# A change to a kernel

A Trainium2 kernel in raw Bass. Each change is traced through the code before it is run; then its result is given, and at the end why.

## The inputs

From the reference program:

~~~python
D_MODEL = 1024
BATCH = 1
SEQ = 128
DEPTH = 2
DEC_BATCH = 1
DEC_SEQ = 512
PAST_LEN = 128
GRID_W = 64
D_MIX = D_MODEL
D_ATTN = D_MIX // 2
D_CONV = D_MIX - D_ATTN
N_HEADS = 4
HEAD_DIM = D_ATTN // (2 * N_HEADS)
V_DIM = 2 * HEAD_DIM
CONV_W = 3
D_FF = 2816
ROPE_BASE = 10000.0
EPS = 1e-6
Q_BLOCK = 128
N_MOD = 6
D_IN = 3 * D_ATTN + 3 * D_CONV
SPLITS = (D_ATTN, 2 * D_ATTN, 3 * D_ATTN, 3 * D_ATTN + D_CONV, 3 * D_ATTN + 2 * D_CONV)
kernel_name = 'hybrid_diffattn_shortconv_dit_step'
_drawn_inputs = setup_inputs
def setup_inputs(seed: int = 0) -> dict:
    key = jax.random.key(seed)
    ks = jax.random.split(key, 24)
    f32 = jnp.float32
    nrm = lambda k, shape, s: jax.random.normal(k, shape, f32) * s
    return {
        'x_prompt': nrm(ks[0], (BATCH, SEQ, D_MODEL), 1.0),
        'x_sample': nrm(ks[1], (DEC_BATCH, DEC_SEQ, D_MODEL), 1.0),
        'cache_k': nrm(ks[2], (DEC_BATCH, DEPTH, PAST_LEN, N_HEADS, 2, HEAD_DIM), 1.0),
        'cache_v': nrm(ks[3], (DEC_BATCH, DEPTH, PAST_LEN, N_HEADS, V_DIM), 1.0),
        'c': nrm(ks[4], (DEC_BATCH, D_MODEL), 1.0),
        'c_ctx': nrm(ks[5], (D_MODEL,), 1.0),
        'w_mod': nrm(ks[6], (DEPTH, D_MODEL, N_MOD * D_MODEL), D_MODEL ** -0.5),
        'b_mod': nrm(ks[7], (DEPTH, N_MOD * D_MODEL), 0.02),
        'norm1_g': 1.0 + nrm(ks[8], (DEPTH, D_MODEL), 0.02),
        'w_in': nrm(ks[9], (DEPTH, D_MODEL, D_IN), D_MODEL ** -0.5),
        'q_norm_g': 1.0 + nrm(ks[10], (DEPTH, HEAD_DIM), 0.02),
        'k_norm_g': 1.0 + nrm(ks[11], (DEPTH, HEAD_DIM), 0.02),
        'lambda_q1': nrm(ks[12], (DEPTH, HEAD_DIM), 0.1),
        'lambda_k1': nrm(ks[13], (DEPTH, HEAD_DIM), 0.1),
        'lambda_q2': nrm(ks[14], (DEPTH, HEAD_DIM), 0.1),
        'lambda_k2': nrm(ks[15], (DEPTH, HEAD_DIM), 0.1),
        'subln_g': 1.0 + nrm(ks[16], (DEPTH, V_DIM), 0.02),
        'conv_w': nrm(ks[17], (DEPTH, CONV_W, D_CONV), CONV_W ** -0.5),
        'conv_norm_g': 1.0 + nrm(ks[18], (DEPTH, D_CONV), 0.02),
        'w_out': nrm(ks[19], (DEPTH, D_MIX, D_MODEL), D_MIX ** -0.5),
        'norm2_g': 1.0 + nrm(ks[20], (DEPTH, D_MODEL), 0.02),
        'w_up': nrm(ks[21], (DEPTH, D_MODEL, 2 * D_FF), D_MODEL ** -0.5),
        'ffn_conv_w': nrm(ks[22], (DEPTH, CONV_W, 2 * D_FF), CONV_W ** -0.5),
        'w_down': nrm(ks[23], (DEPTH, D_FF, D_MODEL), D_FF ** -0.5),
    }
def setup_inputs(seed=0):
    import zlib
    import numpy as np
    out = dict(_drawn_inputs(seed))
    spreads = {}
    factors = {'norm1_g': 2.932,
     'q_norm_g': 8.0,
     'lambda_q1': 3.171,
     'lambda_q2': 4.166,
     'lambda_k2': 5.615,
     'subln_g': 6.35,
     'conv_norm_g': 5.401,
     'norm2_g': 3.163}
    for name, (base, spread) in spreads.items():
        noise = np.random.default_rng([zlib.crc32(name.encode()), seed]).standard_normal(out[name].shape)
        drawn = base * np.exp(spread * noise) if base else spread * noise
        out[name] = __import__('jax').numpy.asarray(drawn.astype(out[name].dtype))
    for name, factor in factors.items():
        out[name] = (out[name] * factor).astype(out[name].dtype)
    return out
~~~

## The kernel

This version passes the check below. Parts that the changes do not touch are left out, as marked.

~~~python
import math
from contextlib import ExitStack
import concourse.bass as bass
import numpy as np
from concourse import mybir
F32 = mybir.dt.float32
F32R = mybir.dt.float32r
ALU = mybir.AluOpType
ACT = mybir.ActivationFunctionType
AX = mybir.AxisListType
ds = bass.ds
P = 128
# ... lines 13 to 23 left out
T = 644
# ... lines 25 to 27 left out
NT = len(TOK_TILES)
# ... lines 29 to 33 left out
B_SUM, C_SUM = 6, 400
# ... lines 35 to 46 left out
CHUNKS = [6, 6, 5, 5]
# ... lines 48 to 92 left out
def s_gates(c):
    return [g for g in range(CH0[c], CH0[c] + CHUNKS[c]) if g not in CLASSIC]
def bank_set(g):
    step = sum(len(s_gates(c)) - 1 for c in range(chunk_of(g)))
    return (step + g - s_gates(chunk_of(g))[0]) % 2
def down_banks(c, m):
    last = bank_set(s_gates(c)[-1])
    other = BANKS[1 - last][0:2]
    return [other, (2, 5), BANKS[last][0:2]][m % 3]
def a22_block(g):
    return 7 - (g - s_gates(chunk_of(g))[0]) % 2
def s1_block(g):
    return (8, 1)[(g - s_gates(chunk_of(g))[0]) % 2]
S_GATES = [g for g in range(N_GATE) if g not in CLASSIC]
def su(l, g):
    return S_LAYER * l + S_GATES.index(g)
def loaded(l, g, b):
    if b >= 6 or b == 1:
        return 16 * (sum(b in (a22_block(j), s1_block(j)) for j in S_GATES) * l
                     + sum(b in (a22_block(j), s1_block(j)) for j in S_GATES if j <= g))
    return 16 * (su(l, g) + 1)
def summed(l, g):
    return 16 * (su(l, g) + 1)
def dm(l, c, m):
    return 8 * (len(CHUNKS) * l + c) + m
def dq(l, c, q):
    return 2 * (len(CHUNKS) * l + c) + q // 2
V_BMOD, V_N1, V_N2, V_CONV, V_CNG, V_SUB, V_FFN = 0, 48, 56, 64, 76, 80, 128
V_FT = 2 * FF // P
V_N = V_FFN + 3 * V_FT
ROUNDS = NH * NT
HALVES = 24
N_SMALL = 8
N_ROWS = 10
# ... lines 127 to 133 stand in the diff
    return 2 if l is not None and h == GAP_A[l] + 1 else MOD_BANK
def sum_bank(l, h):
    return 4 if l and h == 1 else mod_bank(l, h)
LAM_INIT = [0.8 - 0.6 * math.exp(-0.3 * i) for i in range(DEPTH)]
def hybrid_step(nc, x_prompt, x_sample, cache_k, cache_v, c_sample, c_ctx, w_mod, b_mod, norm1_g, w_in, q_norm_g,
                k_norm_g, lambda_q1, lambda_k1, lambda_q2, lambda_k2, subln_g, conv_w, conv_norm_g, w_out,
                norm2_g, w_up, ffn_conv_w, w_down, ident_in, rope_in, y_prompt, y_sample, new_k, new_v):
    ctx = ExitStack()
    with ctx:
        def sb(name, shape, dt=F32, scope=None):
            return (scope or ctx).enter_context(nc.sbuf_tensor(name, shape, dt))
        def sem(name):
            return ctx.enter_context(nc.semaphore(name))
        x = sb("x", [P, KT, T])
        raw_all = sb("raw_all", [P, 9 * BLK])
        early = ExitStack()
        pre_w = sb("pre_w", [P, MOD_PRE // 2, SLOT], scope=early)
        early.close()
        w_hi = sb("w_hi", [P, 2, SLOT], F32R)
        w_lo = sb("w_lo", [P, 2, SLOT], F32R)
        rms5 = sb("rms5", [P, NT])
        rms5b = sb("rms5b", [P, NT])
        ssq = sb("ssq", [P, T])
        sq = sb("sq", [P, T])
        diag = sq
        tmp = sb("tmp", [P, 2, T])
        ident = sb("ident", [P, P])
        ones = sb("ones", [P, P])
        junk = sb("junk", [P, VD])
        rope = sb("rope", [P, 2, 4, HD])
        vecs = sb("vecs", [P, DEPTH, V_N])
        modv = sb("modv", [P, NMOD, KT, 2])
        gain = sb("gain", [P, KT, 2])
        cT = sb("cT", [P, KT, QUAD])
# ... lines 168 to 247 left out
        ps = ctx.enter_context(nc.psum_tensor("ps", [P, 8, 512], F32))
# ... lines 249 to 281 left out
        sum_ready = sem("sum_ready")
# ... lines 283 to 288 left out
        conv_full, cg_read, xb_read = sem("conv_full"), sem("cg_read"), sem("xb_read")
# ... lines 290 to 292 left out
        orms_ready, on_ready, oT_full, oT_hi, oT_read, mix_ready = (
            sem(s) for s in ("orms_ready", "on_ready", "oT_full", "oT_hi", "oT_read", "mix_ready"))
# ... lines 295 to 330 left out
        def _(sp):
# ... lines 332 to 367 left out
            for l in range(DEPTH):
# ... lines 369 to 485 left out
                def down_block(c, q):
                    last = s_gates(c)[-1]
                    if q == 0:
                        sp.wait_ge(up_lo[1], su(l, last) + 1)
                        for b in (2, 4):
                            sp.wait_ge(sum_full[b], summed(l, last))
                        sp.wait_ge(sum5_ready, su(l, last) + 1)
                    elif q == 1:
                        sp.wait_ge(up_lo[3], su(l, last) + 1)
# ... lines 495 to 517 left out
        def _(pool):
# ... lines 519 to 532 left out
            for l in range(DEPTH):
# ... lines 534 to 545 left out
                def add_block(dst, src, which):
                    pool.dma_start(raw_f[:, BLK * dst:BLK * (dst + 1)], raw_f[:, BLK * src:BLK * (src + 1)],
                                   accum_op=ALU.add).then_inc(sum_full[which], 16)
# ... lines 549 to 557 left out
                for k in range(POOL_FULL, KT):
                    pool.wait_ge(xr_ready, KT * l + k + 1)
                    part = hfull[:, k, C_PROMPT:C_PROMPT + SEQ]
                    nc.gpsimd.tensor_scalar(part, part, gain[:, k, 0:1], modv[:, 3, k, 0:1], ALU.mult, ALU.add
                                            ).then_inc(hp_ready, 1)
                first_sum(FIRST)
                for g in S_GATES:
# ... lines 565 to 573 left out
                    nc.gpsimd.tensor_tensor(b5, b5, b2, ALU.add).then_inc(sum5_ready, 1)
# ... lines 575 to 587 left out
        def _(pe):
# ... lines 589 to 598 left out
            def mod_sum(l, h, u, b):
                if b in homes:
                    buf, full = homes[b]
                    pe.wait_ge(full, pair_landed(l, h))
                    wu = buf[:, u, :].rearrange("p (t n) -> p t n", n=UC)
                    if b != "x" and u == 0:
                        pe.wait_ge(mod_ready, MOD_LAYER_G * l + h + MOD_PRE_G)
                elif b == "q":
                    pe.wait_ge(modq_full[2 * h + u], 16 * (l + 1))
                    wu = mod_q[:, 2 * h + u, :].rearrange("p (t n) -> p t n", n=UC)
                    if u == 0 and not (l and h):
                        pe.wait_ge(mod_ready, MOD_LAYER_G * l + h + MOD_PRE_G)
                else:
                    if h and u == 0:
                        pe.wait_ge(mod_ready, h)
                    pe.wait_ge(pre_full[h + 4 * u], 32)
                    wu = pre_unit(h + 4 * u).rearrange("p (t n) -> p t n", n=UC)
                for part in range(2):
                    for q in range(4):
                        k = 4 * part + q
                        ins = mm(ps[QUAD * q:QUAD * (q + 1), sum_bank(l, h), u * UC:(u + 1) * UC], cT[:, k, :],
                                 wu[:, k, :], start=part == 0, stop=part == 1)
                ins.then_inc(mod_used, 1)
            def mod_turn(l, h):
                if l is None:
                    pe.wait_ge(row_read, h + 1)
                else:
                    pe.wait_ge(row_read, MOD_LAYER_G * l + h + (MOD_PRE_G + 1))
                if l and h == 1:
                    pe.wait_ge(mod_ready, MOD_LAYER_G * l + MOD_PRE_G + 1)
                for t in range(4):
                    ins = nc.tensor.transpose(ps[:, mod_bank(l, h), t * P:(t + 1) * P],
                                              mod_row[:, t * P:(t + 1) * P], ident[:, :])
                ins.then_inc(modT_full, 1)
# ... lines 633 to 638 stand in the diff
                        pe.wait_ge(sq_ready, 16 * l + KT * (1 + which // 2))
                    for t in range(NT):
                        c0 = C_SUM + NT * last + t
                        ins = mm(ps[:, B_SUM, c0:c0 + 1], part[:, TOK_TILES[t]:TOK_TILES[t] + P], ones[:, 0:1],
                                 start=True, stop=True)
                ins.then_inc(stat_full, 1)
            def spread(l, which, t0=0, t1=NT):
                for t, off, n, h, p0 in TILE_CUTS:
                    if not t0 <= t < t1:
                        continue
                    if off == 0:
                        pe.wait_ge(diag_ready, 3 * NT * l + (NT * which + t + 1))
                    ins = mm(ps[:, B_RMS[which][h], p0:p0 + n], ones[:, :], diag[:, t * P + off:t * P + off + n],
                             start=True, stop=True)
                    if off + n == P:
                        ins.then_inc(rb_full, 1)
            pe.sem_inc(unit_done[0], 1)
            pe.sem_inc(unit_done[1], 1)
            pe.sem_inc(stat_full, 1)
            def turn_out(j):
                kh, t = divmod(j, NT)
                if j in YT_WAITS:
                    pe.wait_ge(x_ready, 16 * DEPTH + YT_WAITS[j])
                if j >= 8:
                    pe.wait_ge(yT_read, j - 7)
                for s in range(4):
                    ins = nc.tensor.transpose(ps[:, YT_BANKS[j], s * P:(s + 1) * P],
                                              x[:, 4 * kh + s, TOK_TILES[t]:TOK_TILES[t] + P], ident[:, :])
                ins.then_inc(yT_full, 1)
            def pre_sum(h):
                for u in range(2):
                    mod_sum(None, h, u, None)
            def x_sample(ks):
                for k in ks:
# ... lines 673 to 716 left out
            for l in range(DEPTH):
                if l:
                    stat(l, 0, lambda: mod_sum(l, 0, 0, "q"))
# ... lines 720 to 857 left out
                    ins.then_inc(qk_full, 1)
                def key_tiles(i):
                    return [0] if i % NT == 0 else [1, 2, 3, 4, 5]
                def transposes(i):
                    pe.wait_ge(a_ready, ROUNDS * l + (i + 1))
                    if i:
                        pe.wait_ge(aT_ready, ROUNDS * l + i)
                    for j in range(len(key_tiles(i))):
                        ins = nc.tensor.transpose(probsT[:, j * P:(j + 1) * P], probs[:, i % 2, 0, j * P:(j + 1) * P],
                                                  ident[:, :])
                    ins.then_inc(aT_full, 1)
                def pv(i):
                    pe.wait_ge(aT_ready, ROUNDS * l + (i + 1))
                    if i:
                        pe.wait_ge(o_read, ROUNDS * l + i)
                    else:
                        pe.wait_ge(mod_ready, MOD_LAYER_G * l + (MOD_PRE_G + 6))
                    tiles, hd = key_tiles(i), i // NT
                    for j, kt in enumerate(tiles):
                        ins = mm(ps[:, 7, 0:VD], aT[:, j * P:(j + 1) * P], v[:, kt, hd * VD:(hd + 1) * VD],
                                 start=j == 0, stop=j == len(tiles) - 1)
                    ins.then_inc(pv_full, 1)
                pe.wait_ge(v_ready, NT * l + 2)
                pe.wait_ge(v_in, 16 * l + 16)
                for i in range(HALVES):
                    conv_half(i)
                    if i == 0:
                        mod_turn(l, 5)
                        pe.wait_ge(v_ready, NT * l + NT)
                    if i < ROUNDS:
                        qk_scores(i)
                    if 2 <= i < ROUNDS + 2:
                        pv(i - 2)
                    if 1 <= i < ROUNDS + 1:
# ... lines 892 to 903 stand in the diff
                                  for half in (w_hi, w_lo))
                        out = ps[:, 2 * j + h, 0:HALF]
                        for k in range(k0, k1):
                            if n == 0 and j == 0 and k >= 4:
                                pe.wait_ge(mix_ready, MIXN * l + (4 * h + k - 3))
                            hh, hl = (part[:, k, h * HALF:(h + 1) * HALF] for part in (h_hi, h_lo))
                            mm(out, wh[:, k, :], hh, start=k == 0, stop=False)
                            mm(out, wh[:, k, :], hl, start=False, stop=False)
                            ins = mm(out, wl[:, k, :], hh, start=False, stop=k == KT - 1)
                        if k1 == KT and h:
                            ins.then_inc(unit_done[b] if j else out_full, 1)
                    if n == 0:
# ... lines 916 to 923 stand in the diff
                        for h in range(2):
                            chain(0, h, 4)
                            chain(1, h, 4)
                    else:
                        for j in range(2):
                            pe.wait_ge(x_ready, 16 * l + (2 * n + j + 7))
                            chain(j, 0)
                            if l < LAST:
                                if n == 1 and j == 0:
                                    pair_sum(6)
                                elif n > 1 and j == 0:
                                    mod_turn(l, n + 5)
                                elif n > 1:
                                    pair_sum(n + 6)
                            chain(j, 1)
                            if l < LAST:
                                if n == 1 and j == 0:
                                    mod_turn(l, 6)
                                elif n == 1:
                                    pair_sum(7)
                pe.wait_ge(o_read, ROUNDS * l + ROUNDS)
                for n in range(4):
                    pe.wait_ge(split_full[n % 2], usable(l, O_U + n))
                    out_unit(n, n % 2)
                if l < LAST:
                    mod_turn(l, 9)
                stat(l, 2)
                mod_sum(l, GAP_A[l], 0, "t")
                spread(l, 2)
                mod_sum(l, GAP_A[l], 1, "t")
                for u in range(2):
                    mod_sum(l, GAP_A[l] + 1, u, "x")
                def gate_tile(g, k):
                    wh, wl = (half[:, g, :].rearrange("p (s t n) -> p s t n", s=2, n=P) for half in (w_hi, w_lo))
# ... lines 958 to 1075 left out
        def _(act):
# ... lines 1077 to 1107 left out
            A(xsq[:, 0, :], xin[:, 0, :], ACT.Square, accum_out=rms5[:, 0:1])
            for j in range(2):
                act.wait_ge(xs_in[j], 16)
                cols = slice(j * D // 2, (j + 1) * D // 2)
                for t in range(1, NT):
                    ins = A(xsq[:, t, cols], xin[:, t, cols], ACT.Square,
                            accum_out=(rms5b if j else rms5)[:, t:t + 1])
            ins.then_inc(halves_ready, 1)
            def rms_of(l, which, scale):
                act.wait_ge(sum_ready, 3 * l + (1 + which))
                A(rms5[:, :], rms5[:, :], ACT.Sqrt, bias=eps[:, :], scale=scale).then_inc(rms_ready, 1)
# ... lines 1119 to 1138 left out
            for l in range(DEPTH):
                def split_hi(n, i=None, size=SLOT):
                    split_hi_of(l, n, i, size)
                def rms(which, scale):
                    rms_of(l, which, scale)
# ... lines 1144 to 1183 left out
                def item(p, t):
# ... lines 1185 to 1189 left out
                    A(sq[:, 0:D_ATTN], ps[:, t, :], ACT.Square).then_inc(qsq_ready, 1)
# ... lines 1191 to 1226 left out
                for i in range(HALVES):
# ... lines 1228 to 1233 left out
                        else:
                            act.wait_ge(conv_full, 18 * l + (3 * unit + i % 4 + 1))
                        A(cgb[:, tile, h * HALF:(h + 1) * HALF], ps[:, h, 0:HALF], ACT.Copy).then_inc(cg_read, 1)
                    if 1 <= i < ROUNDS + 1:
                        w = P if (i - 1) % NT == 0 else N_KEY
                        act.wait_ge(aT_full, ROUNDS * l + i)
                        A(aT[:, 0:w], probsT[:, 0:w], ACT.Copy).then_inc(aT_ready, 1)
                    if i < ROUNDS:
                        w = P if i % NT == 0 else N_KEY
                        if i == 0:
                            act.wait_ge(nk_out, 16 * l + 16)
                            act.wait_ge(out_done, 16 * l + 16)
                        act.wait_ge(max_ready, ROUNDS * l + (i + 1))
                        for s in range(2):
                            ins = A(probs[:, i % 2, s, 0:w], scores[:, s * N_KEY:s * N_KEY + w], ACT.Exp,
                                    bias=nbias[:, i % 2, s:s + 1], scale=SCALE,
                                    accum_out=sums[:, i % 2, s:s + 1])
                        ins.then_inc(exp_done, 1)
                    if 2 <= i < ROUNDS + 2:
                        r = i - 2
                        act.wait_ge(pv_full, ROUNDS * l + (r + 1))
                        A(o[:, r, :], ps[:, 7, 0:VD], ACT.Copy)
                        A(junk[:, :], ps[:, 7, 0:VD], ACT.Square, accum_out=ssq_o[:, r:r + 1]
                          ).then_inc(o_read, 1)
                    if i % 4 == 0 and unit:
                        split_hi(C_U + unit + 1)
                    if 2 <= i < ROUNDS + 2:
                        if r == ROUNDS - 1:
                            act.drain()
                            A(ssq_o[:, :], ssq_o[:, :], ACT.Sqrt, bias=eps[:, :], scale=1.0 / VD
                              ).then_inc(orms_ready, 1)
                for t in range(NT):
                    c0 = TOK_TILES[t]
# ... lines 1267 to 1273 stand in the diff
                    for k in range(4):
                        act.wait_ge(tmp_ready, NORMED * l + (NORM1 + 4 * h + k + 1))
                        for c0, n, hf, p0, s in PIECES:
                            if hf == h:
                                ins = A(h_hi[:, 4 + k, c0:c0 + n], tmp_h[:, k, p0:p0 + n], ACT.Copy)
                        ins.then_inc(hh_ready, 1)
                def square(k, i=None):
                    act.wait_ge(x_ready, at(16 * l + (KT + k + 1), i, 2))
                    kx = at(k % KT * T, i, 2 * T)
                    A(sq[:, :], xf[:, ds(kx, T)] if i is not None else xf[:, kx:kx + T], ACT.Square
                      ).then_inc(sq_ready, 1)
                for n in range(4):
                    square(2 * n)
                    if l < LAST:
                        rows(l, 6 + n)
                    square(2 * n + 1)
                    if n < 3:
                        split_hi(O_U + n + 2)
                split_hi(G_U + 1)
                rms(2, 1.0 / D)
                A(junk[:, 1:2], eps[:, :], ACT.Silu)
                def h_full(k):
                    act.wait_ge(xr_ready, KT * l + k + 1)
                    for c0, n, s in ((C_PROMPT, SEQ, 0), (C_SAMPLE, DEC, 1))[0 if k < POOL_FULL else 1:]:
                        ins = A(hfull[:, k, c0:c0 + n], hfull[:, k, c0:c0 + n], ACT.Identity,
                                bias=modv[:, 3, k, s:s + 1], scale=gain[:, k, s:s + 1])
                    ins.then_inc(hf_ready, 1)
                def h_high(k):
                    act.wait_ge(hf_ready, KT * l + k + 1)
                    if k >= POOL_FULL:
                        act.wait_ge(hp_ready, (KT - POOL_FULL) * l + (k - POOL_FULL + 1))
                    base = k // KH * T
                    A(hb_hi[:, k % KH, base:base + T], hfull[:, k, :], ACT.Copy).then_inc(hh2_ready, 1)
                for k in range(KT):
# ... lines 1308 to 1403 left out
                for c in range(len(CHUNKS)):
# ... lines 1405 to 1434 left out
                    last = CH0[c] + CHUNKS[c] - 1
                    c21(last)
                    centre(last, 1)
                    down_split_hi(c, 1)
                    silu(last)
                    gate_hi(last)
                    if last + 1 == HELD:
# ... lines 1442 to 1444 left out
                    if last + 1 == HELD:
# ... lines 1446 to 1467 left out
        def _(dve):
            V = nc.vector
            def first_post(h):
                dve.wait_ge(modT_full, h + 1)
                turned = ps[:, MOD_BANK, :].rearrange("p (v t q m) -> p v t m q", v=2, q=4, m=QUAD)
                for vec in range(2):
                    V.tensor_reduce(modv[:, vec, 2 * h:2 * h + 2, :], turned[:, vec, :, 0:2, :], axis=AX.X, op=ALU.add)
                dve.drain()
                bias = vecs[:, 0, V_BMOD:V_BMOD + 2 * KT].rearrange("p (v k) -> p v k", v=2)
                V.tensor_tensor(modv[:, 0:2, 2 * h:2 * h + 2, :], modv[:, 0:2, 2 * h:2 * h + 2, :],
                                bias[:, :, 2 * h:2 * h + 2].unsqueeze(3).broadcast_to([P, 2, 2, 2]), ALU.add
                                ).then_inc(mod_ready, 1)
            def mod_post(l, h):
# ... lines 1481 to 1488 left out
                V.tensor_reduce(half, ps[:, mod_bank(l, h), :].rearrange("p (t q m) -> p t m q", q=4, m=QUAD)[
                    :, :, 0:2, :], axis=AX.X, op=ALU.add)
                dve.drain()
                V.tensor_tensor(half, half, bias.unsqueeze(2).broadcast_to([P, 4, 2]), ALU.add
                                ).then_inc(mod_ready, 1)
            V.memset(crow[:, :], 0.0)
            V.memset(ones[:, :], 1.0)
            dve.drain()
            dve.sem_inc(const_ready, 1)
            V.memset(vrow[:, :, :, :], 0.0)
            V.memset(eps[:, :], EPS)
            V.memset(rms5b[:, :], 0.0)
            V.memset(cT[:, :, :], 0.0)
            dve.drain()
            dve.sem_inc(const_ready, 1)
            for b in range(2):
                dve.sem_inc(split_full[b], 1)
            dve.sem_inc(x_ready, KT)
            dve.sem_inc(ssq_ready, 1)
            for a, e in ((0, 1), (C_SAMPLE - 1, C_SAMPLE), (T - 2, T)):
                V.memset(x[:, :, a:e], 0.0)
            for j in range(2):
                dve.wait_ge(xT_full, j + 1)
                V.tensor_copy(x[:, 4 * j:4 * j + 4, C_PROMPT:C_PROMPT + SEQ],
                              ps[:, j, :].rearrange("p (t n) -> p t n", n=P)).then_inc(xT_read, 1)
            for k in range(KT):
                dve.wait_ge(xT_full, k + 3)
                V.tensor_copy(x[:, k, C_SAMPLE:C_SAMPLE + DEC], ps[:, (2 + k) % 5, :]).then_inc(xT_read, 1)
                if k == 2:
                    dve.wait_ge(setup_full, 1)
                    V.tensor_copy(cT[:, :, 0:2].rearrange("p t s -> p s t"),
                                  ps[:, 7, 0:2 * KT].rearrange("p (s t) -> p s t", s=2)).then_inc(setup_read, 1)
                    dve.drain()
                    dve.sem_inc(cT_ready, 1)
                elif k == KT - 2:
                    dve.wait_ge(halves_ready, 1)
                    V.tensor_tensor(rms5[:, :], rms5[:, :], rms5b[:, :], ALU.add).then_inc(sum_ready, 1)
            dve.wait_ge(setup_full, 2)
            V.tensor_copy(vecs[:, 0, :], ps[:, 5, 0:V_N])
# ... lines 1528 to 1535 stand in the diff
                for t in range(NT):
                    V.tensor_scalar(diag[:, t * P:(t + 1) * P], ident[:, :], rms5[:, t:t + 1], None, ALU.mult
                                    ).then_inc(diag_ready, 1)
            reciprocals_of(0, 0)
            def split_lo_of(l, n, i=None, size=SLOT):
                b = n % 2
                dve.wait_ge(hi_done[b], at(l * SPLIT_SLOT + (n // 2 + 1), i))
                V.tensor_tensor(w_lo[:, b, 0:size], raw[:, b, 0:size], w_hi[:, b, 0:size].bitcast(F32),
                                ALU.subtract).then_inc(split_full[b], 1)
            dve.wait_ge(rows_copied, 1)
            for l in range(DEPTH):
                V.tensor_scalar(vecs[:, l, V_SUB:V_SUB + 1], vecs[:, l, V_SUB:V_SUB + 1], 1.0 - LAM_INIT[l], None,
                                ALU.mult)
            lv = lamb[:, :, :, :].rearrange("p (a c) l n -> p a c (l n)", c=2)
            V.tensor_tensor(lamp[:, :, :, :].rearrange("p a l n -> p a (l n)"), lv[:, :, 0, :], lv[:, :, 1, :],
                            ALU.mult)
            dve.drain()
            V.tensor_reduce(lam_s[:, :], lamp[:, :, :, :].rearrange("p a l n -> p (a l) n"), axis=AX.X, op=ALU.add
                            ).then_inc(lam_ready, 1)
            def first_part_lo(j):
                dve.wait_ge(part_hi, j + 1)
                V.tensor_tensor(w_lo[:, 0, j * QC:(j + 1) * QC], raw[:, 0, j * QC:(j + 1) * QC],
                                w_hi[:, 0, j * QC:(j + 1) * QC].bitcast(F32), ALU.subtract).then_inc(part_lo, 1)
            first_part_lo(0)
            first_post(0)
            for l in range(DEPTH):
                def split_lo(n, i=None, size=SLOT):
                    split_lo_of(l, n, i, size)
                def gains(vec, gain_col, k0=0, k1=KT):
                    V.scalar_tensor_tensor(out=gain[:, k0:k1, :], in0=modv[:, vec + 1, k0:k1, :], scalar=1.0,
                                           in1=vecs[:, l, gain_col + k0:gain_col + k1].unsqueeze(2).broadcast_to(
                                               [P, k1 - k0, 2]), op0=ALU.add, op1=ALU.mult)
                def reciprocals(which):
                    reciprocals_of(l, which)
# ... lines 1570 to 1574 left out
                def norm_pair(k0):
                    def scaled(i, pieces):
                        for c0, n, h, p0, s in pieces:
                            ins = V.scalar_tensor_tensor(
                                out=hn[:, i % 4, c0:c0 + n], in0=x[:, i, c0:c0 + n], scalar=gain[:, i, s:s + 1],
                                in1=ps[:, B_RMS[0][h], p0:p0 + n], op0=ALU.mult, op1=ALU.mult)
                        ins.then_inc(tmp_ready, 1)
                    def low(k, s):
                        c0, n = ((C_PROMPT, SEQ), (C_SAMPLE, DEC))[s]
                        dve.wait_ge(hh_ready, 2 * k + s + 1)
                        V.scalar_tensor_tensor(
                            out=h_lo[:, k, c0:c0 + n], in0=hn[:, k % 4, c0:c0 + n], scalar=modv[:, 0, k, s:s + 1],
                            in1=h_hi[:, k, c0:c0 + n].bitcast(F32), op0=ALU.add, op1=ALU.subtract
# ... lines 1588 to 1600 left out
                    dve.drain()
                def norm_tiles(k0, k1):
                    dve.wait_ge(rb_full, 3 * NT * l + NT)
                    for i in range(k0, k1 + 1):
                        if i < k1:
                            if i >= 4:
                                dve.wait_ge(h_ready, NORM1 * l + 2 * (i - 3))
                            for c0, n, h, p0, s in PIECES:
                                ins = V.scalar_tensor_tensor(
                                    out=hn[:, i % 4, c0:c0 + n], in0=x[:, i, c0:c0 + n], scalar=gain[:, i, s:s + 1],
                                    in1=ps[:, B_RMS[0][h], p0:p0 + n], op0=ALU.mult, op1=ALU.mult)
                                if c0 != C_SAMPLE:
                                    ins.then_inc(tmp_ready, 1)
                        if i >= k0 + 1:
                            k = i - 1
                            for s, (c0, n) in enumerate(((C_PROMPT, SEQ), (C_SAMPLE, DEC))):
                                dve.wait_ge(hh_ready, NORMED * l + 2 * k + s + 1)
                                V.scalar_tensor_tensor(
                                    out=h_lo[:, k, c0:c0 + n], in0=hn[:, k % 4, c0:c0 + n],
                                    scalar=modv[:, 0, k, s:s + 1], in1=h_hi[:, k, c0:c0 + n].bitcast(F32),
                                    op0=ALU.add, op1=ALU.subtract).then_inc(h_ready, 1)
                    dve.drain()
                def rope_tables():
                    dve.wait_ge(mod_used, MOD_LAYER * l + MOD_PRE + 1)
                    dve.wait_ge(rope_full, 16)
                    for a in range(2):
                        g4 = qkg[:, a, l, :].unsqueeze(1).broadcast_to([P, 4, HD])
                        V.tensor_tensor(rope_q[:, a, 0, :, :], rope[:, 0, :, :], g4, ALU.mult)
                        for m in range(2):
                            def member(ap, m):
                                return ap.rearrange("p (a m n) -> p a m n", m=2, n=16)[:, :, m, :]
                            V.tensor_tensor(member(rope_q[:, a, 1, :, :].rearrange("p t n -> p (t n)"), m),
                                            member(rope[:, 1, :, :].rearrange("p t n -> p (t n)"), m),
                                            g4.rearrange("p t (a m n) -> p t a m n", m=2, n=16)[:, :, :, 1 - m, :],
                                            ALU.mult)
                def clear_pads():
# ... lines 1637 to 1639 left out
                    dve.drain()
                if l:
                    clear_pads()
                    gains(0, V_N1)
                    dve.drain()
# ... lines 1645 to 1650 left out
                else:
                    for k in range(0, KT, 2):
                        if k:
                            first_post(k // 2)
                        dve.drain()
                        gains(0, V_N1, k, k + 2)
                        dve.drain()
# ... lines 1658 to 1665 left out
                    dve.drain()
                    for j in range(DEPTH):
                        V.tensor_scalar(neglam[:, j:j + 1], neglam[:, j:j + 1], -LAM_INIT[j], None, ALU.add)
# ... lines 1669 to 1673 left out
                def group_sums(n):
                    dve.wait_ge(qsq_ready, 2 * NT * l + (n + 1))
                    V.tensor_reduce(st8[:, n % 2, :], groups(sq[:, 0:D_ATTN]), axis=AX.X, op=ALU.add
                                    ).then_inc(qsum_ready, 1)
                for p in range(3):
# ... lines 1679 to 1681 left out
                    for t in range(NT if p < 2 else 0):
# ... lines 1683 to 1695 left out
                        dve.drain()
                        V.tensor_tensor(groups(q), groups(q),
                                        st8[:, n % 2, :].unsqueeze(2).broadcast_to([P, 8, HD]), ALU.mult)
                        dve.drain()
                        if t < NT - 1:
                            group_sums(n + 1)
                        if t == 0:
                            V.tensor_tensor(groups(qn[:, 0, :]), groups(q),
                                            qkg[:, p, l, :].unsqueeze(1).broadcast_to([P, 8, HD]), ALU.mult
                                            ).then_inc(qk_ready, 1)
                            continue
                        V.tensor_tensor(groups(rt[:, 0, :]), groups(q),
                                        rope_q[:, p, 0, t - 1, :].unsqueeze(1).broadcast_to([P, 8, HD]), ALU.mult)
                        for m in range(2):
# ... lines 1710 to 1712 left out
                            V.tensor_tensor(member(rt[:, 1, :], m).rearrange("p (g a) n -> p g a n", a=2),
                                            member(q, 1 - m).rearrange("p (g a) n -> p g a n", a=2), sn, ALU.mult)
                        dve.drain()
                        V.tensor_tensor(qn[:, t, :], rt[:, 0, :], rt[:, 1, :], ALU.add).then_inc(qk_ready, 1)
# ... lines 1717 to 1719 left out
                for i in range(HALVES):
                    unit, tile, h = i // 4, (i % 4) // 2, i % 2
                    pair, kind = divmod(unit, 3)
                    if 1 <= i < ROUNDS + 1:
# ... lines 1724 to 1727 left out
                        dve.drain()
                        V.tensor_tensor(rec[:, r, 1:2], rec[:, r, 1:2], neglam[:, l:l + 1], ALU.mult)
                        V.tensor_scalar(probs[:, r, 0, 0:w], probs[:, r, 0, 0:w], rec[:, r, 0:1], None, ALU.mult)
                        dve.drain()
                        V.scalar_tensor_tensor(out=probs[:, r, 0, 0:w], in0=probs[:, r, 1, 0:w],
                                               scalar=rec[:, r, 1:2], in1=probs[:, r, 0, 0:w], op0=ALU.mult,
                                               op1=ALU.add).then_inc(a_ready, 1)
                    if i == ROUNDS + 2:
                        dve.wait_ge(orms_ready, l + 1)
                        V.reciprocal(ssq_o[:, :], ssq_o[:, :])
                        dve.drain()
                        V.tensor_tensor(o[:, :, :], o[:, :, :],
                                        ssq_o[:, :].unsqueeze(2).broadcast_to([P, ROUNDS, VD]),
                                        ALU.mult).then_inc(on_ready, 1)
# ... lines 1742 to 1745 left out
                            dve.wait_ge(conv_full, 18 * l + (3 * unit + i % 4 + 1))
                        cols = slice(h * HALF, (h + 1) * HALF)
                    z = cgb[:, tile, :]
                    if kind == 1:
                        dve.wait_ge(cg_read, 8 * l + (4 * pair + i % 4 + 1))
                        V.tensor_tensor(z[:, cols], ps[:, h, 0:HALF], z[:, cols], ALU.mult).then_inc(xb_read, 1)
                    elif kind == 2:
                        k = 2 * pair + tile
                        V.tensor_tensor(y[:, k, cols], ps[:, h, 0:HALF], tap[:, tile, cols], ALU.mult
                                        ).then_inc(xb_read, 1)
                    if i < ROUNDS:
                        w = P if i % NT == 0 else N_KEY
                        dve.wait_ge(qk_full, ROUNDS * l + (i + 1))
                        V.reduce_max(mx[:, i % 2, :],
                                     scores[:, 0:2 * N_KEY].rearrange("p (s n) -> p s n", s=2)[:, :, 0:w], AX.X)
                        dve.drain()
                        V.tensor_scalar(nbias[:, i % 2, :], mx[:, i % 2, :], -SCALE, None, ALU.mult
                                        ).then_inc(max_ready, 1)
                    if unit and i % 4 == (2 if kind == 1 else 1):
                        split_lo(C_U + unit + 1)
                    if kind == 1 and h:
                        def cw(j):
                            w = V_CONV + 4 * j + 2 * pair + tile
                            return vecs[:, l, w:w + 1]
                        dve.drain()
                        V.tensor_scalar(tap[:, tile, :], z, cw(1), None, ALU.mult)
                        for j, off in ((0, 0), (2, 2)):
                            dve.drain()
                            V.scalar_tensor_tensor(out=tap[:, tile, 1:T - 1], in0=z[:, off:off + T - 2],
                                                   scalar=cw(j), in1=tap[:, tile, 1:T - 1], op0=ALU.mult, op1=ALU.add)
                        dve.drain()
                    elif kind == 2 and h:
                        dve.drain()
# ... lines 1779 to 1791 stand in the diff
                    V.scalar_tensor_tensor(out=h_lo[:, 0:4, c0:c0 + P],
                                           in0=ps[:, OT_BANKS[t], :].rearrange("p (s n) -> p s n", n=P),
# ... lines 1794 to 1800 stand in the diff
                    dve.wait_ge(rb_full, 3 * NT * l + (NT + (NT if h else 3)))
                    segs = [(c0, n, p0) for c0, n, hf, p0, s in PIECES if hf == h]
                    for i in range(4 + LAG):
                        if i < 4:
                            for c0, n, p0 in segs:
                                ins = V.scalar_tensor_tensor(out=tmp_h[:, i, p0:p0 + n], in0=y[:, i, c0:c0 + n],
                                                             scalar=vecs[:, l, V_CNG + i:V_CNG + i + 1],
                                                             in1=ps[:, B_RMS[1][h], p0:p0 + n],
                                                             op0=ALU.mult, op1=ALU.mult)
                            ins.then_inc(tmp_ready, 1)
                        if i >= LAG:
                            k = i - LAG
                            dve.wait_ge(hh_ready, NORMED * l + (NORM1 + 4 * h + k + 1))
                            for c0, n, p0 in segs:
                                ins = V.tensor_tensor(h_lo[:, 4 + k, c0:c0 + n], tmp_h[:, k, p0:p0 + n],
                                                      h_hi[:, 4 + k, c0:c0 + n].bitcast(F32), ALU.subtract)
                            ins.then_inc(mix_ready, 1)
                    dve.drain()
                def add_to_x(banks, vec, k, i, signal):
                    for c0, n, h, p0, s in PIECES:
                        g0 = (vec * KT + k) * 2 + s
                        gate = mf[:, g0:g0 + 1] if i is None else mf[:, ds(i * 4 + g0, 1)]
                        a = k * T + c0
                        xs = xf[:, a:a + n] if i is None else xf[:, ds(i * (2 * T) + a, n)]
                        ins = V.scalar_tensor_tensor(out=xs, in0=ps[:, banks[h], p0:p0 + n], scalar=gate, in1=xs,
                                                     op0=ALU.mult, op1=ALU.add)
                    ins.then_inc(signal, 1)
                def add_square(k, i, last):
                    dve.wait_ge(sq_ready, at(16 * l + (KT + k + 1), i, 2))
                    ins = V.tensor_tensor(ssq[:, :], ssq[:, :], sq[:, :], ALU.add)
                    if last:
                        ins.then_inc(ssq_ready, 1)
                    else:
                        dve.drain()
                V.memset(ssq[:, :], 0.0)
# ... lines 1836 to 1850 left out
                dve.drain()
# ... lines 1852 to 1857 left out
                for i in range(KT + 2):
                    if i < KT:
                        V.tensor_tensor(hfv[:, i, :, :], x[:, i, :].rearrange("p (h n) -> p h n", h=2),
                                        ps[:, b0:b1 + 1, 0:HALF], ALU.mult).then_inc(xr_ready, 1)
# ... lines 1862 to 1879 left out
                def taps(g, s, j):
                    w = V_FFN + j * V_FT + s * (V_FT // 2) + g
                    u = ub_held if g == HELD else ub
                    return V.scalar_tensor_tensor(out=cen[:, s, 1:T - 1], in0=u[:, s, j:j + T - 2],
                                                  scalar=vecs[:, l, w:w + 1], in1=cen[:, s, 1:T - 1], op0=ALU.mult,
                                                  op1=ALU.add)
# ... lines 1886 to 1893 left out
                def gate_mult(g):
# ... lines 1895 to 1897 left out
                    V.tensor_tensor(gt[:, :], cen[:, 0, :], cen[:, 1, :], ALU.mult).then_inc(gm_ready, 1)
# ... lines 1899 to 1918 left out
                def c11(g):
# ... lines 1920 to 1922 left out
                    V.tensor_tensor(ub[:, 0, 0:HALF], ps[:, BANKS[bank_set(g)][2], 0:HALF], s1[:, :], ALU.add
                                    ).then_inc(c11_ready, 1)
                def c22(g):
# ... lines 1926 to 1928 left out
                    V.scalar_tensor_tensor(out=ub[:, 1, HALF:T], in0=ps[:, BANKS[bank_set(g)][0], 0:HALF],
                                           scalar=-1.0, in1=p5[:, :], op0=ALU.mult, op1=ALU.subtract
                                           ).then_inc(c22_ready, 1)
                def c12(g):
# ... lines 1933 to 1935 left out
                    V.tensor_tensor(ub[:, 0, HALF:T], ps[:, BANKS[bank_set(g)][1], 0:HALF], u2[:, :], ALU.add
# ... lines 1937 to 1942 left out
                dve.drain()
                V.scalar_tensor_tensor(out=h22, in0=h11, scalar=-1.0, in1=h22, op0=ALU.mult, op1=ALU.subtract
# ... lines 1945 to 1947 left out
                V.scalar_tensor_tensor(out=h21, in0=h22, scalar=-1.0, in1=h21, op0=ALU.mult, op1=ALU.subtract
# ... lines 1949 to 1955 left out
                for c in range(len(CHUNKS)):
# ... lines 1957 to 1990 left out
                    last = CH0[c] + CHUNKS[c] - 1
                    first_taps(last)
                    last_taps(last)
                    gate_mult(last)
                    gate_lo(last)
                    down_split_lo(c, 1)
                    final = c == len(CHUNKS) - 1
                    if final and l < LAST:
                        V.memset(ssq[:, :], 0.0)
# ... lines 2000 to 2003 left out
                    if last + 1 == HELD:
# ... lines 2005 to 2011 left out
                    if last + 1 == HELD:
# ... lines 2013 to 2031 left out
def _tables():
# ... lines 2033 to 2036 left out
    ang = np.concatenate([np.tile(pos.astype(np.float32)[:, None] * inv[None], (1, 2))
                          for pos in (tok // GRID_W, tok % GRID_W)], axis=1)
    sign = np.tile(np.repeat(np.float32([-1, 1]), nf), 2)
    both = np.stack([np.cos(ang), np.sin(ang) * sign]).astype(np.float32)
# ... lines 2041 to 2062 left out
~~~

## The check

Each version is built for the chip and then run in the instruction-level simulator with its race detector on. The run must end, and the outputs must be finite and agree with the reference within bounds. A version can fail by a data race, a semaphore race, a deadlock, NaN or inf, wrong values, a read of memory that it has not written, or a refusal by the build. The simulator fills memory that was never written with NaN and refuses most reads of bytes that still belong to an earlier tile. The race detector takes semaphore waits and drains, with what follows from them, as order. Queue order serves between TensorE's matmuls and transposes, except in the row-tile case below; on another engine it does not order a compute instruction's write after an earlier compute instruction's read, whatever the distance. It also counts as data races, when nothing orders them, two engines on one PSUM bank and 32-partition quadrant, reads included; two matmuls from different row tiles of one tiling mode into one bank and quadrant; and two Pool instructions in which different Q7 cores both read or both write the same 16 partitions, the cores being counted from each operand's start partition. A wait on an engine's compute instruction covers its earlier compute instructions. Most reads of SBUF or PSUM bytes last written under another tensor's name are refused, padding included.

## Change 1, to the kernel above

~~~diff
--- before.py
+++ after.py
@@ -127,7 +127,7 @@
 YT_BANKS = [6, 7, 0, 1, 3, 4, 2, 5, 6, 7]
 YT_EARLY = 3
 YT_WAITS = {0: 4, 2: 6, 4: 7, NT: KT}
-OT_BANKS = [2, 3, 4, 0, 1]
+OT_BANKS = [2, 3, 4, 7, 5]
 MOD_BANK = 7
 PRE_SLOT = {0: 0, 4: 2, 1: 1, 5: 3, 2: 4, 6: 5, 3: 6, 7: 7}
 def mod_bank(l, h):
@@ -633,6 +633,8 @@
             def stat(l, which, between=None):
                 pe.wait_ge(ssq_ready, 3 * l + (1 + which))
                 for last, part in enumerate((ssq, sq)):
+                    if last and which == 1:
+                        break
                     if last and between:
                         between()
                     if last and which != 1:
@@ -892,12 +894,11 @@
                         transposes(i - 1)
                 pe.wait_ge(on_ready, l + 1)
                 for t in range(NT):
-                    if t == 3:
-                        stat(l, 1)
                     for hd in range(NH):
                         ins = nc.tensor.transpose(ps[:, OT_BANKS[t], hd * P:(hd + 1) * P], o[:, hd * NT + t, :],
                                                   ident[:, :])
                     ins.then_inc(oT_full, 1)
+                stat(l, 1)
                 def out_unit(n, b):
                     def chain(j, h, k0=0, k1=KT):
                         wh, wl = (half[:, b, :].rearrange("p (t n) -> p t n", n=UC)[:, :, j * P:(j + 1) * P]
@@ -916,8 +917,8 @@
                         pe.wait_ge(x_ready, 16 * l + 8)
                         pe.wait_ge(oT_read, NT * l + 3)
                         chain(1, 0, 0, 4)
+                        pe.wait_ge(oT_read, NT * l + NT)
                         spread(l, 1)
-                        pe.wait_ge(oT_read, NT * l + NT)
                         chain(1, 1, 0, 4)
                         chain(0, 0, 0, 4)
                         chain(0, 1, 0, 4)
@@ -1267,7 +1268,7 @@
                     act.wait_ge(oT_full, NT * l + (t + 1))
                     A(h_hi[:, 0:4, c0:c0 + P], ps[:, OT_BANKS[t], :].rearrange("p (s n) -> p s n", n=P), ACT.Copy,
                       scale=vecs[:, l, V_SUB:V_SUB + 1]).then_inc(oT_hi, 1)
-                    if t == 2:
+                    if t == NT - 1:
                         rms(1, 1.0 / D_CONV)
                 split_hi(C_U + 7)
                 for h in range(2):
@@ -1528,8 +1529,11 @@
             def reciprocals_of(l, which):
                 if l or which:
                     dve.wait_ge(stat_full, 3 * l + (1 + which))
-                    V.tensor_reduce(rms5[:, :], ps[:, B_SUM, C_SUM:C_SUM + 2 * NT].rearrange(
-                        "p (a t) -> p t a", a=2), axis=AX.X, op=ALU.add).then_inc(sum_ready, 1)
+                    if which == 1:
+                        V.tensor_copy(rms5[:, :], ps[:, B_SUM, C_SUM:C_SUM + NT]).then_inc(sum_ready, 1)
+                    else:
+                        V.tensor_reduce(rms5[:, :], ps[:, B_SUM, C_SUM:C_SUM + 2 * NT].rearrange(
+                            "p (a t) -> p t a", a=2), axis=AX.X, op=ALU.add).then_inc(sum_ready, 1)
                 dve.wait_ge(rms_ready, 3 * l + (1 + which))
                 V.reciprocal(rms5[:, :], rms5[:, :])
                 dve.drain()
@@ -1779,13 +1783,12 @@
                         if k == 0:
                             V.tensor_tensor(ssq[:, :], y[:, k, :], y[:, k, :], ALU.mult)
                         else:
-                            ins = V.tensor_tensor(sq[:, :], y[:, k, :], y[:, k, :], ALU.mult)
+                            V.tensor_tensor(sq[:, :], y[:, k, :], y[:, k, :], ALU.mult)
+                            dve.drain()
+                            ins = V.tensor_tensor(ssq[:, :], ssq[:, :], sq[:, :], ALU.add)
                             if k == 3:
                                 ins.then_inc(ssq_ready, 1)
                             dve.drain()
-                            if k < 3:
-                                V.tensor_tensor(ssq[:, :], ssq[:, :], sq[:, :], ALU.add)
-                                dve.drain()
                 for t in range(NT):
                     c0 = TOK_TILES[t]
                     dve.wait_ge(oT_hi, NT * l + (t + 1))
@@ -1794,7 +1797,7 @@
                                            scalar=vecs[:, l, V_SUB:V_SUB + 1],
                                            in1=h_hi[:, 0:4, c0:c0 + P].bitcast(F32),
                                            op0=ALU.mult, op1=ALU.subtract).then_inc(oT_read, 1)
-                    if t == 2:
+                    if t == NT - 1:
                         reciprocals(1)
                 split_lo(C_U + 7)
                 for h in range(2):
~~~

### Trace

1. The hunks, in order.
- `OT_BANKS`: output-transpose tiles 3 and 4 move from PSUM banks 0, 1 to banks 7, 5.
- `stat`: for `which == 1` the loop breaks before its second part, `sq`.
- PE output turn: `stat(l, 1)` moves from before t=3 to after t=4.
- `out_unit(0)`: the wait `oT_read >= NT*l + NT` now precedes `spread(l, 1)`.
- ACT: `rms(1, ...)` moves from t=2 to t=4.
- `reciprocals_of`: for `which == 1`, a `tensor_copy` of 5 columns of bank 6 replaces the 2-by-5 reduce.
- DVE conv: the k=3 square is also added into `ssq`; `ssq_ready` rides on that add.
- DVE: `reciprocals(1)` moves from t=2 to t=4.

2. Tile 3 in bank 7: can the transpose overwrite a `pv` result still being read? `pv(i)` writes `ps[:, 7, 0:VD]`; ACT reads it with a Copy and then a Square carrying `o_read`. The last round is i-2 = 19, in trip 21. ACT then drains and increments `orms_ready` on the Sqrt. DVE waits `orms_ready` at `i == ROUNDS + 2` = 22 and signals `on_ready`. PE waits `on_ready >= l+1` before t=0. Both ACT reads of bank 7 therefore precede the transpose. The other user, `mod_turn(l, 5)` at i=0, is read by DVE's `mod_post`, and `pv(0)` waits `mod_ready` at MOD_PRE_G+6 before writing. Nothing is left open on bank 7 beforehand.

3. Tile 4 in bank 5: which earlier data is there? `probsT` is 640 fp32 wide, so it spans more than one bank; its base line is left out. If it covers bank 5, ACT's copy into `aT` increments `aT_ready`, and `pv(19)` on PE waits `aT_ready >= ROUNDS*l + 20`. If the scores cover it instead, ACT's Exp is their last reader, and DVE's `a_ready` gates `transposes(19)`, which follows that Exp. Either reading is ordered before the t=4 transpose on PE.

4. What writes banks 7 and 5 next? In `out_unit(0)`, `chain(j, h)` writes bank `2*j + h`: 2, then 3, 0, 1. Only `chain(1, 0, 0, 4)` (bank 2) runs after `oT_read >= 3`; tile 0 held bank 2, so its DVE reader is done, and ACT's reader precedes it through `oT_hi`. `spread(l, 1)` writes `B_RMS[1]`, whose values are left out and may be 5 or 7. It now follows `oT_read >= NT*l + 5`; the fifth increment comes from DVE's read of bank 5 and covers its read of bank 7, each preceded by ACT's through `oT_hi`. `mod_turn(l, 6)` and `pair_sum` come at n=1, later still. That moved wait closes the new overlap.

5. Banks 0 and 1 no longer hold tiles. Does `chain(0, ...)` still wait for the conv readers? The last conv half, i=23, is read by DVE before its output-turn loop. `chain(0, 0, 0, 4)` comes after `oT_read` 5, a DVE increment issued afterwards, and a wait on an engine's compute instruction covers its earlier compute instructions. ACT's conv copies are also ahead of its `oT_hi`. Closed.

6. Can the later `stat`, `rms` and `reciprocals` deadlock? PE does t=0..4 with no intervening wait, then waits `ssq_ready >= 3l+2`, which DVE raised in trip 23, ahead of its output loop. ACT does five copies on `oT_full` 1..5, then waits `sum_ready`. DVE does five subtractions on `oT_hi` 1..5, then waits `stat_full >= 3l+2`. PE needs neither of them to reach `stat_full`. DVE then raises `sum_ready`, ACT raises `rms_ready`, and DVE raises `diag_ready` five times. Meanwhile PE runs `chain(1, 0, 0, 4)` and waits for `oT_read` 5, raised before `reciprocals(1)`, then for `diag_ready` in `spread`. `split_hi(C_U+7)` and `split_lo(C_U+7)` follow on both engines; with six conv units that is O_U+1, not the unit n=0 needs. The chain of waits has no cycle.

7. Semaphore counts: `stat` still increments `stat_full` once after its loop, and the break leaves `ins` as the t=4 matmul of `ssq`. `sum_ready` rises once on either branch. `ssq_ready` rises once, at k=3 only. The thresholds `3*l + 1 + which` still match.

8. The sum itself. k=0: `ssq = y*y`. k=1: `sq = y*y`, drain, `ssq += sq`, drain. k=2 is the same. k=3 is the same, with the increment on the add. Is a read-after-write or a reuse of `sq` unordered? A drain stands after the square and another after the add, so the next `sq` write follows the previous read. The k=0 write is separated from k=1's add by the drain after k=1's square. Before, the third square reached the total as a second matmul set; now all four squares are in `ssq`. Values agree apart from rounding order.

9. `stat` part 0 writes bank 6, columns 400 to 404, with `start=True, stop=True`; these are exactly `C_SUM:C_SUM + NT`. The copy reads 5 of them into `rms5`, shape [P, 5]. The stale columns 405 to 409 are not read for which=1. For which=2 both parts are still written and reduced. The Trainium skill (PSUM) lets VectorE read PSUM and makes a start matmul overwrite, so the copy is legal and gets fresh values.

10. `diag = sq`: DVE writes `diag` in `reciprocals(1)`. PE no longer reads `sq` in `stat` here, and DVE's own last read of it, the k=3 add, is followed by a drain. PE's `spread` waits `diag_ready`. The later `V.memset(ssq)` follows the `stat_full` wait, so PE's `ssq` reads are finished.

11. Does `chain(1, 0, 0, 4)` see its columns? It reads half 0, columns 0 to 321; `oT_read` 3 covers tiles 0, 1 and 2, as needed. Nothing in this change moves that requirement. `rb_full` still rises once per tile in `spread`, so the thresholds NT+3 and 2*NT in the conv normalisation are reached.

12. Weighing: no printed line yields a fault. The riskiest new access is the t=3/t=4 transposes into banks 7 and 5 against the later `spread`; `pe.wait_ge(on_ready, l + 1)`, the earlier `aT_ready` wait and the moved `oT_read` wait close it. The residual doubt is the left-out `B_RMS` and `probsT` placement. The forecast is a pass.

Verdict before the run: it passes the check (chance of passing: 88 in 100).

### Result

The version passed the check.

## Why change 1 passed

A near version failed with a data race:

~~~text
PsumBankConflict: PSUM bank conflict (core 0): PE WRITE(ps) and the earlier DVE READ(ps) both use PSUM bank 0, partitions 0-31, and nothing orders them: the earlier instruction is DVE instruction #348 and engine PE is only synchronized with DVE instructions through #347.
Prior Instruction I-15800 : DVE TensorTensor wait:S[conv_full]>=18 out=[dt.float32@y_set+1932:[[2576, 128], [1, 322]]] in=[dt.float32@ps_set:[[4096, 128], [1, 322]], dt.float32@tmp_set+644:[[1288, 128], [1, 322]]] op=AluOpType.mult  update:S[xb_read]++1
[cut]
~~~

From that version to this one:

~~~diff
--- before.py
+++ after.py
@@ -128,5 +128,5 @@
 YT_EARLY = 3
 YT_WAITS = {0: 4, 2: 6, 4: 7, NT: KT}
-OT_BANKS = [2, 3, 4, 0, 1]
+OT_BANKS = [2, 3, 4, 7, 5]
 MOD_BANK = 7
 PRE_SLOT = {0: 0, 4: 2, 1: 1, 5: 3, 2: 4, 6: 5, 3: 6, 7: 7}
@@ -918,6 +918,6 @@
                         pe.wait_ge(oT_read, NT * l + 3)
                         chain(1, 0, 0, 4)
+                        pe.wait_ge(oT_read, NT * l + NT)
                         spread(l, 1)
-                        pe.wait_ge(oT_read, NT * l + NT)
                         chain(1, 1, 0, 4)
                         chain(0, 0, 0, 4)
~~~

The easiest place to break was the transposes for t=3 and t=4. In the passing kernel `stat(l, 1)` stood before t=3. Its wait on `ssq_ready` follows DVE's last conv products, so the transposes into banks 0 and 1 came after those reads. Change 1 moves `stat` behind the loop, leaving `pe.wait_ge(on_ready, l + 1)`.

DVE signals `on_ready` in trip 22 before the same trip's `V.tensor_tensor(y[:, k, cols], ps[:, h, 0:HALF], ...)`. The message fits: the read of bank 0 waits `conv_full` for 18 (3·5+2+1, so i=22), writes y at 1932 = 3·644, and is #348, while PE is synchronized through #347. The PE writer is likely the t=3 transpose; the message does not name it.

`OT_BANKS = [2, 3, 4, 7, 5]` keeps those transposes off banks 0 and 1. On bank 7, ACT's reads precede `orms_ready` and hence `on_ready`. Which attention buffer last used bank 5 before the t=4 transpose is not printed. The moved `oT_read` wait holds `spread` until tiles 3 and 4 are read; that overlap is likely its reason, but `B_RMS` is not printed and that order with the new banks was not run.

The deciding rule, two engines on one bank and quadrant need an order, comes from the message and the Trainium skill (PSUM).

On a chip. No chip run of this version is shown, and a pass in the simulator leaves that open.

The trace in hindsight. The forecast was right. Step 2 decided bank 7: its last `pv` readers precede `on_ready`. Step 5 covers the conv readers of banks 0 and 1 for the chains, but no step says that moving `stat` takes the `ssq_ready` wait away from t=3, the gap the near version fell into.

Step 8 is false in "the third square reached the total as a second matmul set": with k = 0 to 3 it was the fourth, k=3; the first three were already in `ssq`.

Step 3 rests on the left-out placement of `probsT` and `scores`, step 4 on `B_RMS`, and step 6's "O_U+1" on left-out unit constants. The pass settles for the simulator the doubt about banks 5 and 7, not their layout.

To carry over. When a block is moved past PSUM writes, list the waits inside it and check which earlier readers of those banks only they covered; a signal on a compute instruction, such as `on_ready`, covers the compute instructions its engine issued before it, not the next read.
